# A change to a kernel

A Trainium2 kernel in Tile for eight cores. Each change is traced through the code before it is run; then its result is given, and at the end why.

## The inputs

From the reference program:

~~~python
D_MODEL = 1024
BATCH = 1
SEQ = 512
DEPTH = 2
GRID_W = 64
CTX_LEN = 256
RET_HEADS = 4
RET_DIM = 64
RET_W = RET_HEADS * RET_DIM
RET_CHUNK = 128
MLA_HEADS = 8
MLA_NOPE = 64
MLA_ROPE = 32
MLA_V = 64
MLA_Q_RANK = 256
MLA_KV_RANK = 128
MLA_W = MLA_HEADS * MLA_V
POOL_GROUPS = 4
POOL_WINDOWS = (2, 4, 8, 16)
POOL_W = D_MODEL - RET_W - MLA_W
POOL_GDIM = POOL_W // POOL_GROUPS
MIX_W = RET_W + MLA_W + POOL_W
IN_SIZES = (RET_W, RET_W, RET_W, RET_W, MLA_Q_RANK, MLA_KV_RANK, MLA_ROPE, POOL_W)
IN_W = sum(IN_SIZES)
D_FF = 4 * D_MODEL
Q_BLOCK = 128
ROPE_BASE = 10000.0
EPS = 1e-6
kernel_name = "hybrid_retention_mla_pool_dit"
_drawn_inputs = setup_float32
def setup_float32(seed: int = 0) -> dict:
    key = jax.random.key(0)
    ks = jax.random.split(key, 20)
    f32 = jnp.float32
    def nrm(k, shape, fan_in):
        return jax.random.normal(k, shape, f32) * (fan_in ** -0.5)
    def gain(k, shape):
        return 1.0 + 0.02 * jax.random.normal(k, shape, f32)
    base = 1.0 - 2.0 ** (-5.0 - jnp.arange(RET_HEADS, dtype=f32))
    logit = jnp.log(base) - jnp.log1p(-base)
    ret_decay_logit = jnp.broadcast_to(logit, (DEPTH, 2, RET_HEADS)) + 0.1 * jax.random.normal(ks[12], (DEPTH, 2, RET_HEADS), f32)
    return {
        "x": jax.random.normal(ks[0], (BATCH, SEQ, D_MODEL), f32),
        "c": jax.random.normal(ks[1], (BATCH, D_MODEL), f32),
        "ctx": jax.random.normal(ks[2], (BATCH, CTX_LEN, D_MODEL), f32),
        "c_ctx": jax.random.normal(ks[3], (D_MODEL,), f32),
        "w_ada": nrm(ks[4], (DEPTH, D_MODEL, 6 * D_MODEL), D_MODEL),
        "b_ada": 0.01 * jax.random.normal(ks[5], (DEPTH, 6 * D_MODEL), f32),
        "norm_mix": gain(ks[6], (DEPTH, D_MODEL)),
        "w_in": nrm(ks[7], (DEPTH, D_MODEL, IN_W), D_MODEL),
        "q_norm": gain(ks[8], (DEPTH, MLA_Q_RANK)),
        "w_uq": nrm(ks[9], (DEPTH, MLA_Q_RANK, MLA_HEADS * (MLA_NOPE + MLA_ROPE)), MLA_Q_RANK),
        "kv_norm": gain(ks[10], (DEPTH, MLA_KV_RANK)),
        "w_ukv": nrm(ks[11], (DEPTH, MLA_KV_RANK, MLA_HEADS * (MLA_NOPE + MLA_V)), MLA_KV_RANK),
        "ret_decay_logit": ret_decay_logit,
        "w_pool": nrm(ks[13], (DEPTH, POOL_GROUPS, POOL_GDIM, POOL_GDIM), POOL_GDIM),
        "pool_scale": 1.0 + 0.1 * jax.random.normal(ks[14], (DEPTH, POOL_W), f32),
        "w_out": nrm(ks[15], (DEPTH, MIX_W, D_MODEL), MIX_W),
        "norm_mlp": gain(ks[16], (DEPTH, D_MODEL)),
        "w_ff1": nrm(ks[17], (DEPTH, D_MODEL, D_FF), D_MODEL),
        "w_ff2": nrm(ks[18], (DEPTH, D_FF, D_MODEL), D_FF),
        "norm_final": gain(ks[19], (D_MODEL,)),
    }
def setup_float32(seed=0):
    import zlib
    import numpy as np
    out = dict(_drawn_inputs(seed))
    spreads = {}
    factors = {'norm_mix': 4.255, 'q_norm': 8.0, 'kv_norm': 8.0, 'norm_mlp': 2.839, 'norm_final': 2.899}
    for name, (base, spread) in spreads.items():
        noise = np.random.default_rng([zlib.crc32(name.encode()), seed]).standard_normal(out[name].shape)
        drawn = base * np.exp(spread * noise) if base else spread * noise
        out[name] = __import__('jax').numpy.asarray(drawn.astype(out[name].dtype))
    for name, factor in factors.items():
        out[name] = (out[name] * factor).astype(out[name].dtype)
    return out
def setup_inputs():
    return {k: jnp.asarray(v).astype(jnp.bfloat16) for k, v in setup_float32(0).items()}
~~~

## The kernel

This version passes the check below. Parts that the changes do not touch are left out, as marked.

~~~python
from contextlib import ExitStack
import numpy as np
import concourse.bass as bass
from concourse import mybir
from concourse.masks import make_identity
BF = mybir.dt.bfloat16
F32 = mybir.dt.float32
H16 = mybir.dt.float16
A = mybir.AluOpType
AF = mybir.ActivationFunctionType
X = mybir.AxisListType.X
EPS = 1e-6
def input_shard_spec():
    ax = ("core_a", "core_b", "hbm")
    return {
        "x": (None, ax, None),
        "ctx": (None, ax, None),
        "c": (None, ax),
        "c_ctx": (ax,),
        "w_ada": (None, ax, None),
        "w_ff1": (None, None, ax),
        "w_ff2": (None, ax, None),
    }
def _f16(a):
    return np.ascontiguousarray(a).astype(np.float16)
def _angles(dim):
    n = dim // 4
    inv = 10000.0 ** (-np.arange(n, dtype=np.float64) / n)
    t = np.arange(512)
    row, col = t // 64, t % 64
    return np.concatenate([row[:, None] * inv, col[:, None] * inv], axis=-1)
# ... lines 32 to 64 left out
def kernel(tc, ins, outs):
    nc = tc.nc
    t_fin, t_qk, t_q, t_kpe, t_perm, t_band = _tables()
    d_qk = nc.inline_tensor(t_qk, name="tab_qk")
    d_q = nc.inline_tensor(t_q, name="tab_q")
    d_kpe = nc.inline_tensor(t_kpe, name="tab_kpe")
    d_perm = nc.inline_tensor(t_perm, name="tab_perm")
    d_sel = nc.inline_tensor(_f16(t_fin[:, 0:240]), name="tab_sel")
    d_avg = nc.inline_tensor(np.ascontiguousarray(t_fin[:, 240:]), name="tab_avg")
    d_band = nc.inline_tensor(t_band, name="tab_band")
    base = np.zeros((8, 128, 2), np.float32)
    base[4:, :, 0] = 256.0
    base[4:, :, 1] = 128.0
    d_base = nc.inline_tensor(base, name="tab_base")
    es = ExitStack()
    sb = es.enter_context(tc.sbuf_pool(name="sb", bufs=1))
    psa = es.enter_context(tc.psum_pool(name="psa", bufs=2))
    psb = es.enter_context(tc.psum_pool(name="psb", bufs=4))
    V, S, T, G, SP = nc.vector, nc.scalar, nc.tensor, nc.gpsimd, nc.sync
    sync_dep = mybir.DependencyInfo(mybir.DependencyClass.Sync, mybir.DependencyReason.DATA)
    pid = nc.partition_id()
    hf = pid // 4
    hd = pid % 4
    def after(i, *deps):
        for d in deps:
            tc.add_manual_dep(i.ins, d.ins.name, sync_dep, reason="pace")
        return i
    WARM = {0: 1, 2: 1, 3: 5, 9: 2, 10: 2, 15: 1, 17: 1, 42: 2, 47: 1, 51: 9, 56: 7, 92: 2, 125: 7, 129: 6}
    nps = [0]
    def fill(t):
        for _ in range(WARM.get(nps[0], 0)):
            T.matmul(t[:, 0:512], lhsT=wz[:, 0:128], rhs=wz[:], start=True, stop=True)
        nps[0] += 1
        return t
    def pA():
        return fill(psa.tile([128, 1024], F32, name=f"pA{nps[0]}_", tag="A"))
    def pB():
        return fill(psb.tile([128, 512], F32, name=f"pB{nps[0]}_", tag="B"))
    def st(shape, dt, name, l=""):
        return sb.tile(shape, dt, name=f"{name}{l}", tag=name)
    es.enter_context(tc.manual_schedule())
    rows1 = sb.tile([128, 128], BF, name="rows1")
    rows2 = sb.tile([14, 128], BF, name="rows2")
    crow = sb.tile([2, 128], BF, name="crow")
    ada = sb.tile([128, 6144], BF, name="ada")
    xt = sb.tile([96, 1024], BF, name="xt")
    wAg = sb.tile([128, 8, 256], BF, name="wAg")
    wAc = sb.tile([128, 8, 416], BF, name="wAc")
    wB = sb.tile([128, 8, 256], BF, name="wB")
    wuq = sb.tile([128, 2, 128], BF, name="wuq")
    wukv = sb.tile([128, 128], BF, name="wukv")
    wout = sb.tile([128, 8, 1024], BF, name="wout")
    w1 = sb.tile([128, 8, 512], BF, name="w1")
    w2 = sb.tile([128, 4, 1024], BF, name="w2")
    tabqk = sb.tile([128, 1024], H16, name="tabqk")
    tabq = sb.tile([128, 512], H16, name="tabq")
    tabk = sb.tile([128, 64], H16, name="tabk")
    perm = sb.tile([128, 128], H16, name="perm")
    band = sb.tile([128, 1280], H16, name="band")
    hbase = sb.tile([128, 2], F32, name="hbase")
    dec = sb.tile([1, 16], BF, name="dec")
    pscale = sb.tile([128, 2], BF, name="pscale")
    wpool = sb.tile([64, 2, 64], BF, name="wpool")
    def win(l):
        return ins["w_in"][l].rearrange("(k p) n -> p k n", p=128)
    def load_wac(l, k0, k1):
        return SP.dma_start(out=wAc[:, k0:k1], in_=win(l)[:, k0:k1, 1024:1440])
    def load_wag(l):
        return SP.dma_start(out=wAg[:], in_=win(l)[:, :, 768:1024])
    def load_wb(l, c, src):
        return SP.dma_start(out=wB[:, :, c:c + 64], in_=win(l)[:, :, bass.ds(hd * 64 + src, 64)])
    def load_small(l):
        src = ins["w_uq"][l].rearrange("(k p) n -> p k n", p=128)
        a = SP.dma_start(out=wuq[:, :, 0:96], in_=src[:, :, bass.ds(pid * 96, 96)])
        b = SP.dma_start(out=wukv[:], in_=ins["w_ukv"][l, :, bass.ds(pid * 128, 128)])
        return a, b
    def load_wout(l, i):
        src = ins["w_out"][l]
        if i < 2:
            return SP.dma_start(out=wout[0:64, 4 * i:4 * i + 4, :], in_=src[256 + 256 * i:512 + 256 * i, :].rearrange("(r p) n -> p r n", p=64))
        off = hf * 768 if i == 2 else 768 - hf * 768
        return SP.dma_start(out=wout[64:128, 4 * i - 8:4 * i - 4, :], in_=src[bass.ds(off, 256), :].rearrange("(r p) n -> p r n", p=64))
    def load_w1(l, k0, k1):
        return SP.dma_start(out=w1[:, k0:k1, :], in_=ins["w_ff1"][l].rearrange("(k p) n -> p k n", p=128)[:, k0:k1, :])
    def load_w2(l, k0, k1):
        return SP.dma_start(out=w2[:, k0:k1, :], in_=ins["w_ff2"][l].rearrange("(k p) n -> p k n", p=128)[:, k0:k1, :])
    def load_ada(l, j0, j1):
        return SP.dma_start(out=ada[:, j0 * 1024:j1 * 1024], in_=ins["w_ada"][l, :, j0 * 1024:j1 * 1024])
    SP.dma_start(out=crow[0:1, :], in_=ins["c"][:, :])
    SP.dma_start(out=crow[1:2, :], in_=ins["c_ctx"][:].unsqueeze(0))
    load_ada(0, 0, 2)
    S.dma_start(out=xt[0:64, :], in_=ins["x"][0])
    S.dma_start(out=xt[64:96, :], in_=ins["ctx"][0])
    S.preload_act_table_set("natural_log_exp_and_others")
    SP.dma_start(out=hbase[:], in_=d_base[bass.ds(pid, 1)].rearrange("o p n -> (o p) n"))
    S.dma_start(out=dec[:], in_=ins["ret_decay_logit"][:, :, :].rearrange("l d h -> (l d h)").unsqueeze(0))
    SP.dma_start(out=rows1[0:96, :], in_=ins["b_ada"][:, :].rearrange("l (r p) -> (l r) p", p=128))
    SP.dma_start(out=rows1[96:112, :], in_=ins["norm_mix"][:, :].rearrange("l (r p) -> (l r) p", p=128))
    SP.dma_start(out=tabqk[:], in_=d_qk[:, :])
    load_wac(0, 0, 4)
    SP.dma_start(out=rows1[112:128, :], in_=ins["norm_mlp"][:, :].rearrange("l (r p) -> (l r) p", p=128))
    SP.dma_start(out=rows2[0:8, :], in_=ins["norm_final"][:].rearrange("(r p) -> r p", p=128))
    SP.dma_start(out=rows2[8:12, :], in_=ins["q_norm"][:, :].rearrange("l (r p) -> (l r) p", p=128))
    SP.dma_start(out=rows2[12:14, :], in_=ins["kv_norm"][:, :])
    ident = sb.tile([128, 128], BF, name="ident")
    make_identity(nc, ident[:])
    eps = sb.tile([128, 1], F32, name="eps")
    V.memset(eps[:], EPS)
    wz = sb.tile([128, 512], BF, name="wz")
    V.memset(wz[:], 0.0)
    ones = {}
    for n in (1024, 256, 128, 64):
        ones[n] = sb.tile([128, 128], BF, name=f"ones{n}")
        V.memset(ones[n][:], 1.0 / n)
    one_row = sb.tile([1, 128], BF, name="one_row")
    V.memset(one_row[:], 1.0)
    mxz = sb.tile([128, 6, 97], H16, name="mxz")
    vv = sb.tile([128, 6, 128], H16, name="vv")
    hL = sb.tile([128, 8, 512], H16, name="hL")
    hC = sb.tile([128, 8, 256], H16, name="hC")
    cL = sb.tile([128, 3, 512], H16, name="cL")
    cC = sb.tile([128, 3, 256], H16, name="cC")
    kf = sb.tile([128, 768], H16, name="kf")
    mixr = [sb.tile([128, 8, t], H16, name=f"mixr{t}") for t in (96, 64)]
    LATP = ((0, 3), (3, 6), (6, 8))
    CTXP = ((0, 4), (4, 8))
    ffrL = [sb.tile([128, 8, (b - a) * 64], H16, name=f"ffrL{a}") for a, b in LATP]
    ffrC = [sb.tile([128, 8, (b - a) * 32], H16, name=f"ffrC{a}") for a, b in CTXP]
    modg = [sb.tile([128, 8, n], F32, name=f"modg{i}") for i, n in enumerate((32, 64, 96))]
    ofin = [wout[:, j, :].rearrange("p (b c) -> p b c", b=8) for j in range(4)]
    shared = [hL[:], hC[:], cL[:], cC[:], kf[64:96], wout[:]] + [t[:] for t in mixr + ffrL + ffrC + modg]
    io = sb.tile([128, 1280], H16, name="io")
    G.iota(io[:, 0:1024].rearrange("p (a b) -> p a b", a=4), [[-128, 4], [1, 256]], base=0, channel_multiplier=-1, allow_small_or_imprecise_dtypes=True)
    G.iota(io[:, 1024:1280].rearrange("p (a b) -> p a b", a=2), [[-128, 2], [1, 128]], base=0, channel_multiplier=-1, allow_small_or_imprecise_dtypes=True)
    iof = sb.tile([128, 512], H16, name="iof")
    G.iota(iof[:].rearrange("p (a b) -> p a b", a=2), [[-128, 2], [1, 256]], base=256, channel_multiplier=-1, allow_small_or_imprecise_dtypes=True)
    iob = sb.tile([128, 512], H16, name="iob")
# ... lines 202 to 204 left out
    G.memset(vv[:, :, 64:128], 1.0)
    cc = es.enter_context(tc.collective(replica_groups=[list(range(8))], shared_outs=shared, sems=48))
    sems = list(cc.sems)
    def send(dst, src, repeat=None, rearrange=None, sync=None, sizes=None):
        s = sems.pop(0)
        inc = cc.remote_dma_broadcast_einops(dst, src, remote_sem=s, repeat=repeat, rearrange=rearrange, sizes=sizes)
        trig = cc.last_trigger
        cc.wait_inc(s, inc, acquire=[dst if sync is None else sync])
        return trig
    def send_tok(dst, src):
        n = dst.shape[2]
        return send(dst.rearrange("p k (r t) -> p k r t", r=8), src, repeat="R p k t -> S p k R t", sync=dst)
    pt = psb.tile([128, 144], BF, name="ptr", tag="B")
    T.transpose(pt[:, 142:144], crow[:], ident[0:2, 0:2])
    cT = sb.tile([128, 144], F32, name="cT")
    V.tensor_copy(cT[:, 142:144], pt[:, 142:144])
    nfin = cT[:, 128:136]
    sc = sb.tile([128, 2], F32, name="sc")
    S.activation(sc[:], cT[:, 142:144], AF.Exp, scale=-1.0)
    V.tensor_scalar(sc[:], sc[:], 1.0, None, A.add)
    V.reciprocal(sc[:], sc[:])
    scb = sb.tile([128, 2], H16, name="scb")
    V.tensor_tensor(scb[:], sc[:], cT[:, 142:144], A.mult)
    modf = [sb.tile([128, 6, 8, 2], F32, name=f"modf{l}") for l in range(2)]
    ms_inst = []
    def mods_send(j0, j1, dst):
        p = pB()
        n = (j1 - j0) * 16
        for m in range(j0 * 8, j1 * 8):
            o = (m - j0 * 8) * 2
            T.matmul(p[:, o:o + 2], lhsT=ada[:, m * 128:(m + 1) * 128], rhs=scb[:], start=True, stop=True)
        ms = st([128, n], F32, f"ms{n}")
        ms_inst.append(V.tensor_copy(ms[:], p[:, 0:n]))
        return send(dst[:], ms[:], repeat="R p f -> S p R f")
    def mods_recv(l, j0, j1, dst):
        n = (j1 - j0) * 16
        mv = modf[l][:, j0:j1].rearrange("p j k g -> p (j k g)")
        V.tensor_reduce(mv, dst[:].rearrange("p r c -> p c r"), axis=X, op=A.add)
        m3 = modf[l][:, j0:j1].rearrange("p j k g -> p (j k) g")
        bb = cT[:, 48 * l + j0 * 8:48 * l + j1 * 8].unsqueeze(2).to_broadcast([128, n // 2, 2])
        V.tensor_tensor(m3, m3, bb, A.add)
    def make_gain(l, j, c0, name):
        g = sb.tile([128, 8, 2], F32, name=name)
        nb = cT[:, c0:c0 + 8].unsqueeze(2).to_broadcast([128, 8, 2])
        V.scalar_tensor_tensor(g[:], modf[l][:, j], 1.0, nb, A.add, A.mult)
        return g
    TT = (64, 32)
    C0 = (0, 64)
    x = [sb.tile([128, 8, n], F32, name=f"x{n}") for n in TT]
    xg = [sb.tile([128, 8, n], F32, name=f"xg{n}") for n in TT]
    sq = [sb.tile([128, 8, n], BF, name=f"sq{n}") for n in TT]
    h = [sb.tile([128, 8, n], H16, name=f"h{n}") for n in TT]
    def build_lg():
        pd = pB()
        T.matmul(pd[:, 0:16], lhsT=one_row[:], rhs=dec[:], start=True, stop=True)
        V.tensor_copy(dsel[:].unsqueeze(2), pd[:, 0:16].rearrange("p (a h) -> p a h", h=4)[:, :, bass.ds(hd, 1)])
        S.activation(dab[:], dsel[:], AF.Abs)
        S.activation(dab[:], dab[:], AF.Exp, scale=-1.0)
        S.activation(dab[:], dab[:], AF.Ln, bias=1.0)
    def build_lg2():
        V.scalar_tensor_tensor(lg[:], dsel[:], 0.0, dab[:], A.min, A.subtract)
        V.tensor_scalar(nlg[:], lg[:], -1.0, None, A.mult)
        V.tensor_scalar(lgb[:], lg[:], hbase[:, 0:1], None, A.mult)
        lgb1 = lgb[:].rearrange("p (l d) -> p l d", d=2)[:, :, 1]
        V.tensor_scalar(lgb1, lgb1, -1.0, None, A.mult)
    dsel = sb.tile([128, 4], F32, name="dsel")
    dab = sb.tile([128, 4], F32, name="dab")
    lg = sb.tile([128, 4], F32, name="lg")
    nlg = sb.tile([128, 4], F32, name="nlg")
    lgb = sb.tile([128, 4], F32, name="lgb")
    dpos = sb.tile([128, 1280], H16, name="dpos")
    def build_pos(op, dst):
        for lo, hi, c in ((0, 1024, 0), (1024, 1280, 1)):
            V.tensor_scalar(dst[:, lo:hi], io[:, lo:hi], hbase[:, c:c + 1], 0.0, A.add, op)
    D = [sb.tile([128, 1792], H16, name="D")] * 2
    E1 = sb.tile([128, 1280], H16, name="E1")
    E2 = sb.tile([128, 1280], H16, name="E2")
    E3 = sb.tile([128, 1024], H16, name="E3")
    def decay_exp_a(l):
        n = 1280 if l == 0 else 1024
        S.activation(E1[:, 0:n], dpos[:, 0:n], AF.Exp, scale=lg[:, 2 * l:2 * l + 1])
        S.activation(E2[:, 0:n], io[:, 0:n], AF.Exp, scale=nlg[:, 2 * l + 1:2 * l + 2])
    def decay_exp_b(l):
        S.activation(E3[:, 0:512], iof[:], AF.Exp, scale=lg[:, 2 * l:2 * l + 1], bias=lgb[:, 2 * l:2 * l + 1])
        S.activation(E3[:, 512:1024], iob[:], AF.Exp, scale=lg[:, 2 * l + 1:2 * l + 2], bias=lgb[:, 2 * l + 1:2 * l + 2])
    def decay_mul(l):
        e = G
        e.tensor_tensor(D[l][:, 0:1024], E1[:, 0:1024], E2[:, 0:1024], A.mult)
        if l == 0:
            e.tensor_tensor(D[l][:, 1536:1792], E1[:, 1024:1280], E2[:, 1024:1280], A.mult)
    def decay_add(l):
        G.tensor_tensor(D[l][:, 1024:1536], E3[:, 0:512], E3[:, 512:1024], A.add)
    px = psb.tile([128, 8, 96], BF, name="px", tag="B")
    for k in range(8):
        T.transpose(px[:, k, :], xt[:, k * 128:(k + 1) * 128], ident[0:96, 0:96])
    for g in range(2):
        S.copy(x[g][:], px[:, :, C0[g]:C0[g] + TT[g]])
    for g in range(2):
        S.activation(sq[g][:], x[g][:], AF.Square)
    build_pos(A.max, dpos)
    mods_send(0, 2, modg[0])
    build_pos(A.min, io)
    build_lg()
    after(load_wac(0, 4, 8), ms_inst[0])
    load_wb(0, 0, 0)
    load_wb(0, 64, 256)
    SP.dma_start(out=tabk[64:128, :], in_=d_kpe[bass.ds(pid, 1)].rearrange("o p n -> (o p) n"))
    pn = pB()
    for g in range(2):
        for k in range(8):
            T.matmul(pn[:, C0[g]:C0[g] + TT[g]], lhsT=ones[1024][:], rhs=sq[g][:, k, :], start=k == 0, stop=k == 7)
    r0 = st([128, 96], F32, "rn")
    S.activation(r0[:], pn[:, 0:96], AF.Ln, bias=eps[:])
    S.activation(r0[:], r0[:], AF.Exp, scale=-0.5)
    build_lg2()
    T.transpose(pt[:, 0:128], rows1[:], ident[:])
    T.transpose(pt[:, 128:142], rows2[:], ident[0:14, 0:14])
    S.copy(cT[:, 0:142], pt[:, 0:142])
    for g in range(2):
        c = slice(C0[g], C0[g] + TT[g])
        V.tensor_tensor(xg[g][:], x[g][:], r0[:, c].unsqueeze(1).to_broadcast([128, 8, TT[g]]), A.mult)
    def norm_sq(g, k0, k1, gain, eng=None):
        S.activation(sq[g][:, k0:k1], x[g][:, k0:k1], AF.Square)
        (eng or V).tensor_tensor(xg[g][:, k0:k1], x[g][:, k0:k1], gain[:, k0:k1, g:g + 1].to_broadcast([128, k1 - k0, TT[g]]), A.mult)
    def norm_sum(pn, g, k0, k1, off=None):
        o = C0[g] if off is None else off
        for k in range(k0, k1):
            T.matmul(pn[:, o:o + TT[g]], lhsT=ones[1024][:], rhs=sq[g][:, k, :], start=k == 0, stop=k == 7)
    def norm_rstd(pn, g, off=None):
        o = C0[g] if off is None else off
        r = st([128, TT[g]], F32, f"rn{g}")
        S.activation(r[:], pn[:, o:o + TT[g]], AF.Ln, bias=eps[:])
        S.activation(r[:], r[:], AF.Exp, scale=-0.5)
        return r
    def norm_apply(r, g, k0, k1, shift):
        shp = [128, k1 - k0, TT[g]]
        V.tensor_tensor(xg[g][:, k0:k1], xg[g][:, k0:k1], r[:].unsqueeze(1).to_broadcast(shp), A.mult)
        V.tensor_tensor(h[g][:, k0:k1], xg[g][:, k0:k1], shift[:, k0:k1, g:g + 1].to_broadcast(shp), A.add)
        dst = (hL, hC)[g]
        return send_tok(dst[:, k0:k1], h[g][:, k0:k1])
    silug = sb.tile([128, 4, 96], H16, name="silug")
    def prep_weights(l):
        wk2 = st([128, 8, 64], BF, "wk2", l)
        V.tensor_copy(wk2[:, :, 0:32], wAc[:, :, 384:416])
        V.tensor_copy(wk2[:, :, 32:48], wAc[:, :, 400:416])
        V.tensor_copy(wk2[:, :, 48:64], wAc[:, :, 384:400])
        return wk2
    def prep_uq():
        V.tensor_copy(wuq[:, :, 96:112], wuq[:, :, 80:96])
        V.tensor_copy(wuq[:, :, 112:128], wuq[:, :, 64:80])
    def prep_vm(l):
        wvm = st([128, 8], F32, "wvm", l)
        V.tensor_reduce(wvm[:], wB[:, :, 128:192], axis=X, op=A.add)
        V.tensor_scalar(wvm[:], wvm[:], 1.0 / 64.0, None, A.mult)
        return wvm
    def prep_v(l, wvm, eng, mid=None):
        wvu = st([128, 8, 128], H16, "wvu", l)
        G.tensor_copy(wvu[:, :, 64:128], wB[:, :, 192:256])
        if mid:
            mid()
        eng.tensor_tensor(wvu[:, :, 0:64], wB[:, :, 128:192], wvm[:].unsqueeze(2).to_broadcast([128, 8, 64]), A.subtract)
        return wvu
    kt_inst = []
    wd = psa.tile([128, 1024], F32, name="wd", tag="A")
    def dum(n):
        for _ in range(n):
            T.matmul(wd[:, 0:512], lhsT=wz[:, 0:128], rhs=wz[:], start=True, stop=True)
    def own_mm(l, g, wk2):
        n = TT[g]
        ms = (2,) if l == 1 and g == 1 else (2, 0, 1)
# ... lines 375 to 385 left out
        for k in range(8):
            T.matmul(pk[0:64, 0:n], lhsT=wk2[:, k, :], rhs=h[g][:, k, :], start=k == 0, stop=k == 7)
        return n, ms, m0, sqc, pcv, pk
    def own_stage(l, g, wk2):
        return own_red(l, g, own_mm(l, g, wk2))
    def own_red(l, g, parts):
        n, ms, m0, sqc, pcv, pk = parts
# ... lines 393 to 405 left out
        q0 = 0 if m0 == 0 else 1
        S.activation(rc[:, q0:2], p2[:, 0:128].rearrange("p (m t) -> p m t", t=64)[:, q0:2, 0:n], AF.Ln, bias=eps[:])
        S.activation(rc[:, q0:2], rc[:, q0:2], AF.Exp, scale=-0.5)
        cn = st([128, 3, n], H16, f"cn{n}", l)
        for m in ms:
# ... lines 411 to 416 left out
    def gate_stage(l):
        pg = pB()
        for i in range(2):
            for g in range(2 - l):
                for k in range(8):
                    T.matmul(pg[:, i * 128 + C0[g]:i * 128 + C0[g] + TT[g]], lhsT=wAg[:, k, i * 128:i * 128 + 128], rhs=h[g][:, k, :], start=k == 0, stop=k == 7)
        Tq = 96 if l == 0 else 64
        pgv = pg[:, 0:256].rearrange("p (i t) -> p i t", t=128)[:, :, 0:Tq]
        sg_ = st([128, 2, 96], F32, "sg", l)
        sg = sg_[:, :, 0:Tq]
        S.activation(sg, pgv, AF.Exp, scale=-1.0)
        S.activation(sg, sg, AF.Ln, bias=1.0)
        S.activation(sg, sg, AF.Exp, scale=-1.0)
        sv = silug[64:128, :, 0:Tq].rearrange("p (i e) t -> p e i t", e=2)
        for e in range(2):
            V.tensor_tensor(sv[:, e], pgv[e * 64:e * 64 + 64], sg[e * 64:e * 64 + 64], A.mult)
# ... lines 433 to 435 left out
    def qk_lat(M, parts=((0, 8),), mid=None):
        l = M.l
        qk = pB()
        for i, (k0, k1) in enumerate(parts):
            if i:
                mid()
            for k in range(k0, k1):
                T.matmul(qk[:], lhsT=wB[:, k, 0:128], rhs=hL[:, k, :], start=k == 0, stop=k == 7)
        M.qks = st([128, 512], H16, "qks", l)
        S.copy(M.qks[:], qk[:])
        M.qh = st([64, 384], H16, "qh", l)
        M.kh = st([64, 768], H16, "kh", l)
    def qk_rope(M):
        pp = pB()
        T.matmul(pp[:], lhsT=perm[:], rhs=M.qks[:], start=True, stop=True)
        rt1 = st([128, 512], H16, "rt1", M.l)
        rt2 = st([128, 512], H16, "rt2", M.l)
        V.tensor_tensor(rt1[:], M.qks[:], tabqk[:, 0:512], A.mult)
        V.tensor_tensor(rt2[:], pp[:], tabqk[:, 512:1024], A.mult)
        V.tensor_tensor(M.qh[:, 0:256], rt1[0:64, bass.ds(hf * 256, 256)], rt2[0:64, bass.ds(hf * 256, 256)], A.add)
        V.tensor_tensor(M.kh[:, 0:512], rt1[64:128, :], rt2[64:128, :], A.add)
    def qk_ctx(M):
        qk = pB()
        for k in range(8):
            T.matmul(qk[:, 0:256], lhsT=wB[:, k, 0:128], rhs=hC[:, k, :], start=k == 0, stop=k == 7)
        S.copy(M.kh[:, 512:768], qk[64:128, 0:256])
        if M.l == 0:
            S.mul(M.qh[:, 256:384], qk[0:64, bass.ds(hf * 128, 128)], 0.125)
    def v_proj(M, t0, t1):
        vu = pB()
        for t in range(t0, t1):
            for k in range(8):
                lt = hL[:, k, t * 128:t * 128 + 128] if t < 4 else hC[:, k, t * 128 - 512:t * 128 - 384]
                T.matmul(vu[:, (t - t0) * 128:(t - t0) * 128 + 128], lhsT=lt, rhs=M.wvu[:, k, :], start=k == 0, stop=k == 7)
        S.copy(M.vus[:, t0:t1], vu[:, 0:(t1 - t0) * 128].rearrange("p (a b) -> p a b", b=128))
    def mla_lat(M):
        l = M.l
        qa = pB()
        for m in range(2):
            T.matmul(qa[:], lhsT=wuq[:, m, :], rhs=cL[:, m, :], start=m == 0, stop=m == 1)
        kn = pB()
        T.matmul(kn[0:64, :], lhsT=wukv[:, 0:64], rhs=cL[:, 2, :], start=True, stop=True)
        pv = pB()
        for t in range(4):
            T.matmul(pv[:, t * 64:t * 64 + 64], lhsT=cL[:, 2, t * 128:t * 128 + 128], rhs=wukv[:, 64:128], start=True, stop=True)
        M.qf = st([128, 768], H16, "qf", l)
        qt = st([128, 512], F32, "qt", l)
        S.mul(M.qf[0:64, 0:512], qa[0:64, :], qscale)
        V.tensor_tensor(qt[64:128, :], qa[64:128, :], tabq[64:128, :], A.mult)
        V.tensor_tensor(M.qf[64:96, 0:512], qt[64:96, :], qt[96:128, :], A.add)
        S.copy(kf[0:64, 0:512], kn[0:64, :])
        S.copy(vv[:, 0:4, 0:64], pv[:, 0:256].rearrange("p (a b) -> p a b", b=64))
    def mla_ctx(M):
        kn = pB()
        T.matmul(kn[0:64, 0:256], lhsT=wukv[:, 0:64], rhs=cC[:, 2, :], start=True, stop=True)
        S.copy(kf[0:64, 512:768], kn[0:64, 0:256])
        if M.l == 0:
            qa = pB()
            for m in range(2):
                T.matmul(qa[:, 0:256], lhsT=wuq[:, m, :], rhs=cC[:, m, :], start=m == 0, stop=m == 1)
            S.mul(M.qf[0:96, 512:768], qa[0:96, 0:256], qscale)
        pv = pB()
        for t in range(2):
            T.matmul(pv[:, t * 64:t * 64 + 64], lhsT=cC[:, 2, t * 128:t * 128 + 128], rhs=wukv[:, 64:128], start=True, stop=True)
        S.copy(vv[:, 4:6, 0:64], pv[:, 0:128].rearrange("p (a b) -> p a b", b=64))
    def pool_stage(M):
        l = M.l
        n = 384 if l == 0 else 256
        pp = pB()
        for t in range(4):
            T.matmul(pp[0:64, 0:256], lhsT=M.vus[:, t, 64:128], rhs=band[:, t * 256:t * 256 + 256], start=t == 0, stop=t == 3)
        if l == 0:
            for t in range(2):
                T.matmul(pp[0:64, 256:384], lhsT=M.vus[:, 4 + t, 64:128], rhs=band[:, 1024 + t * 128:1152 + t * 128], start=t == 0, stop=t == 1)
        pls = st([64, 384], H16, "pls", l)
        S.copy(pls[:, 0:n], pp[0:64, 0:n])
        M.pls = pls
    def pool_out(M):
        l = M.l
        n = 384 if l == 0 else 256
        py = pB()
        T.matmul(py[64:128, 0:n], lhsT=wpool[:, l, :], rhs=M.pls[:, 0:n], start=True, stop=True)
        V.tensor_scalar(M.mix[64:128, bass.ds(4 - hf * 4, 4), 0:64], py[64:128, 0:256].rearrange("p (r t) -> p r t", t=64), pscf[64:128, l:l + 1], None, A.mult)
        if l == 0:
            V.tensor_scalar(M.mix[64:128, bass.ds(4 - hf * 4, 4), 64:96], py[64:128, 256:384].rearrange("p (r t) -> p r t", t=32), pscf[64:128, l:l + 1], None, A.mult)
    def scores(M, t):
        s = pA()
        lq = M.qf[0:96, t * 128:t * 128 + 128]
        if t < 4:
            T.matmul(s[:, 0:512], lhsT=lq, rhs=kf[0:96, 0:512], start=True, stop=True)
            T.matmul(s[:, 512:768], lhsT=lq, rhs=kf[0:96, 512:768], start=True, stop=True)
        else:
            T.matmul(s[:, 0:256], lhsT=lq, rhs=kf[0:96, 512:768], start=True, stop=True)
        n = 768 if t < 4 else 256
        V.tensor_reduce(mxz[:, t, 96:97], s[:, 0:n], axis=X, op=A.max)
    def max_row(M, i):
        p = pB()
        for u in range(2):
            T.matmul(p[0:97, u * 128:u * 128 + 128], lhsT=mxz[:, 2 * i + u, :], rhs=ident[:], start=True, stop=True)
        S.mul(M.qf[96:97, i * 256:i * 256 + 256], p[96:97, 0:256], -1.0)
    def probs(M, i, jp):
        p = pB()
        for u in range(2):
            j = 2 * jp + u
            T.matmul(p[:, u * 256:u * 256 + 256], lhsT=kf[0:97, j * 128:j * 128 + 128], rhs=M.qf[0:97, i * 256:i * 256 + 256], start=True, stop=True)
        pv = p[:].rearrange("p (u q) -> p u q", u=2)
        if i < 2:
            S.activation(M.PT[i][:, 2 * jp:2 * jp + 2, :], pv, AF.Exp)
        else:
            S.activation(M.PTc[:], pv, AF.Exp)
    def pv_mm(M, i):
        po = M.pos[i] = (pA() if i < 2 else pB())[:, 0:256]
        if i < 2:
            for t in range(6):
                T.matmul(po, lhsT=vv[:, t, :], rhs=M.PT[i][:, t, :], start=t == 0, stop=t == 5)
        else:
            for t in range(2):
                T.matmul(po, lhsT=vv[:, 4 + t, :], rhs=M.PTc[:, t, :], start=t == 0, stop=t == 1)
    def pv_out(M, i):
        po = M.pos[i]
        rl = M.rl[i][64:128, :]
        S.activation(rl, po[64:128], AF.Ln)
        S.activation(rl, rl, AF.Exp, scale=-1.0)
        if i < 2:
            dst, n = M.mix[0:64, 4 * i:4 * i + 4, 0:64], 64
        else:
            dst, n = M.mix[0:64, :, 64:96], 32
        V.tensor_tensor(dst, po[0:64].rearrange("p (r t) -> p r t", t=n), rl.rearrange("p (r t) -> p r t", t=n), A.mult)
    def ret_scores(M, i):
        s = pB()
        if i < 3:
            for u in range(2):
                t = 2 * i + u
                T.matmul(s[:, u * 256:u * 256 + 256], lhsT=M.kh[:, t * 128:t * 128 + 128], rhs=M.qh[:, 0:256], start=True, stop=True)
            V.tensor_tensor(M.SA[:, i * 512:i * 512 + 512], s[:], D[M.l][:, i * 512:i * 512 + 512], A.mult)
        else:
            for u in range(2):
                T.matmul(s[:, u * 128:u * 128 + 128], lhsT=M.kh[:, 512 + u * 128:640 + u * 128], rhs=M.qh[:, 256:384], start=True, stop=True)
            V.tensor_tensor(M.SA[:, 1536:1792], s[:, 0:256], D[M.l][:, 1536:1792], A.mult)
    def ret_pv(M):
        L0 = M.l == 0
        M.pr = pr = pB()
        for t in range(6):
            T.matmul(pr[64:128, 0:256], lhsT=M.vus[:, t, 0:64], rhs=M.SA[:, t * 256:t * 256 + 256], start=t == 0, stop=t == 5)
        if L0:
            for t in range(2):
                T.matmul(pr[64:128, 256:384], lhsT=M.vus[:, 4 + t, 0:64], rhs=M.SA[:, 1536 + t * 128:1664 + t * 128], start=t == 0, stop=t == 1)
        n = 384 if L0 else 256
        M.sqr = st([128, 384], BF, "sqr", M.l)
        S.activation(M.sqr[64:128, 0:n], pr[64:128, 0:n], AF.Square)
    def ret_out(M):
        L0 = M.l == 0
        n = 384 if L0 else 256
        pw = pB()
        T.matmul(pw[64:128, 0:n], lhsT=ones[64][64:128, 0:64], rhs=M.sqr[64:128, 0:n], start=True, stop=True)
        rr = st([128, 384], F32, "rr", M.l)
        S.activation(rr[64:128, 0:n], pw[64:128, 0:n], AF.Ln, bias=eps[64:128])
        S.activation(rr[64:128, 0:n], rr[64:128, 0:n], AF.Exp, scale=-0.5)
        mix, pr = M.mix, M.pr
        V.tensor_tensor(mix[64:128, bass.ds(hf * 4, 4), 0:64], pr[64:128, 0:256].rearrange("p (r t) -> p r t", t=64), rr[64:128, 0:256].rearrange("p (r t) -> p r t", t=64), A.mult)
        if L0:
            V.tensor_tensor(mix[64:128, bass.ds(hf * 4, 4), 64:96], pr[64:128, 256:384].rearrange("p (r t) -> p r t", t=32), rr[64:128, 256:384].rearrange("p (r t) -> p r t", t=32), A.mult)
    def new_mix(l):
        M = Mix()
        M.l = l
        M.pos = {}
        M.mix = st([128, 8, 96 if l == 0 else 64], H16, f"mix{l}")
        M.vus = st([128, 6, 128], H16, "vus", l)
        M.PT = [st([128, 6, 256], H16, f"PT{i}", l) for i in range(2)]
        M.PTc = st([128, 2, 256], H16, "PTc", l) if l == 0 else None
        M.SA = st([128, 1792], H16, "SA", l)
        M.rl = [st([128, 256], F32, f"rl{i}", l) for i in range(3 - l)]
        return M
    def attend0(M, mods_a, mods_b):
        scores(M, 0)
        scores(M, 1)
        gate_stage(0)
        ret_scores(M, 0)
        v_proj(M, 0, 2)
        v_proj(M, 2, 4)
        max_row(M, 0)
        scores(M, 2)
        ret_scores(M, 1)
        qk_ctx(M)
        for jp in range(3):
            probs(M, 0, jp)
        scores(M, 3)
        v_proj(M, 4, 6)
        ret_scores(M, 2)
        ret_scores(M, 3)
        max_row(M, 1)
        scores(M, 4)
        scores(M, 5)
        for jp in range(3):
            probs(M, 1, jp)
        max_row(M, 2)
        ret_pv(M)
        mods_a()
        pool_stage(M)
        pv_mm(M, 0)
        probs(M, 2, 2)
        ret_out(M)
        pv_out(M, 0)
        pv_mm(M, 1)
        pool_out(M)
        pv_mm(M, 2)
        pv_out(M, 1)
        pv_out(M, 2)
        trig = send(mixr[0][:], M.mix[:], rearrange="R p S f -> S p R f")
        return trig, mods_b()
    def attend1(M):
        scores(M, 0)
        scores(M, 1)
        qk_ctx(M)
        max_row(M, 0)
        scores(M, 2)
        for jp in range(3):
            probs(M, 0, jp)
        scores(M, 3)
        ret_scores(M, 0)
        v_proj(M, 4, 6)
        max_row(M, 1)
        ret_scores(M, 1)
        for jp in range(3):
            probs(M, 1, jp)
        ret_scores(M, 2)
        pool_stage(M)
        pv_mm(M, 0)
        ret_pv(M)
        pv_out(M, 0)
        pool_out(M)
        pv_mm(M, 1)
        ret_out(M)
        pv_out(M, 1)
        return send(mixr[1][:], M.mix[:], rearrange="R p S f -> S p R f")
    def out_proj(l, gain2):
        L0 = l == 0
        Tq = 96 if L0 else 64
        gs = (0, 1) if L0 else (0,)
        mr = mixr[l]
        V.tensor_tensor(mr[64:128, bass.ds(hf * 4, 4), :], mr[64:128, bass.ds(hf * 4, 4), :], silug[64:128, :, 0:Tq], A.mult)
        pn = pA()
        def tail(mp):
            for g in gs:
                norm_sq(g, 2 * mp, 2 * mp + 2, gain2, G if mp < 3 else V)
                norm_sum(pn, g, 2 * mp, 2 * mp + 2, off=512 * g)
        for mp in range(4):
            po = pB()
            for u in range(2):
                m = 2 * mp + u
                for r in range(8):
                    T.matmul(po[:, u * 128:u * 128 + Tq], lhsT=wout[:, r, m * 128:m * 128 + 128], rhs=mr[:, r, :], start=r == 0, stop=r == 7)
            for g in gs:
                for u in range(2):
                    m = 2 * mp + u
                    V.scalar_tensor_tensor(x[g][:, m], po[:, u * 128 + C0[g]:u * 128 + C0[g] + TT[g]], modf[l][:, 2, m, g:g + 1], x[g][:, m], A.mult, A.add)
            if mp:
                tail(mp - 1)
        tail(3)
        r = norm_rstd(pn, 0)
        sh = modf[l][:, 3]
        for k in range(0, 8, 2):
            norm_apply(r, 0, k, k + 2, sh)
        if L0:
            r = norm_rstd(pn, 1, off=512)
            norm_apply(r, 1, 0, 8, sh)
    def relu2(act, m, c, p):
        S.activation(act[:, m, c], p, AF.Relu, scale=1.0 / 16.0)
        V.tensor_tensor(act[:, m, c], act[:, m, c], act[:, m, c], A.mult)
    def w1_piece(act, m, g):
        p = pB()
        n, src, c = (512, hL, slice(0, 512)) if g == 0 else (256, hC, slice(512, 768))
        for k in range(8):
            T.matmul(p[:, 0:n], lhsT=w1[:, k, m * 128:m * 128 + 128], rhs=src[:, k, :], start=k == 0, stop=k == 7)
        relu2(act, m, c, p[:, 0:n])
    def w1_lat(act):
        pa = pA()
        for k in range(8):
            for m in range(2):
                T.matmul(pa[:, m * 512:m * 512 + 512], lhsT=w1[:, k, m * 128:m * 128 + 128], rhs=hL[:, k, :], start=k == 0, stop=k == 7)
        for m in range(2):
            relu2(act, m, slice(0, 512), pa[:, m * 512:m * 512 + 512])
        w1_piece(act, 2, 0)
        w1_piece(act, 3, 0)
    def w2_piece(rhs, n, m, dst, scale, alt):
        p = pB()
        for k in range(4):
            T.matmul(p[:, 0:n], lhsT=w2[:, k, m * 128:m * 128 + 128], rhs=rhs(k), start=k == 0, stop=k == 3)
        pv = p[:, 0:n].rearrange("p (r t) -> p r t", r=8)
        if alt:
            V.tensor_scalar(dst, pv, scale, None, A.mult)
        else:
            S.activation(dst, pv, AF.Copy, scale=scale)
    def ff_send(dst, src):
        return send(dst, src.rearrange("p r m t -> p r (m t)"), rearrange="R p S f -> S p R f")
    def ff_reduce(fr, g, a, b, n, tok):
        pz = pA()
        for r in range(8):
            T.matmul(pz[:, 0:(b - a) * n], lhsT=ident[:], rhs=fr[:, r, :], start=r == 0, stop=r == 7)
        xv = x[g][:, a:b, tok:tok + n]
        V.tensor_tensor(xv, pz[:, 0:(b - a) * n].rearrange("p (m t) -> p m t", t=n), xv, A.add)
    def scale2(l):
        g2s = st([128, 8, 2], F32, "g2s", l)
        V.tensor_scalar(g2s[:], modf[l][:, 5], 256.0, None, A.mult)
        return g2s
    def ffn0(g2s, wk2):
# ... lines 742 to 744 left out
        M = new_mix(1)
        M.wvu = prep_v(1, prep_vm(1), V)
# ... lines 747 to 749 left out
        w1_piece(act, 0, 1)
        mods_recv(1, 0, 6, modg[2])
        gain = make_gain(1, 1, 104, "gain1_1")
        gain_2 = make_gain(1, 4, 120, "gain2_1")
# ... lines 754 to 756 left out
        for m in range(8):
            a, b = LATP[pi]
            w2_piece(lambda k: act[:, k, 0:512], 512, m, fsL[pi][:, :, m - a], g2s[:, m, 0:1], m % 2)
            if m == b - 1:
                trig_l = ff_send(ffrL[pi][:], fsL[pi][:])
                pi += 1
        after(load_wout(1, 0), trig_l)
        load_wout(1, 1)
        cin = lambda k: act[:, k, 512:768]
        def ctx_w2(m):
            q = m // 4
            w2_piece(cin, 256, m, fsC[q][:, :, m - 4 * q], g2s[:, m, 1:2], False)
            if m % 4 == 3:
                ff_send(ffrC[q][:], fsC[q][:])
# ... lines 771 to 791 left out
        for m in range(4, 8):
            ctx_w2(m)
        own_stage(1, 0, wk2)
        ff_reduce(ffrC[0], 1, 0, 4, 32, 0)
        norm_sq(1, 0, 4, gain)
        def mid():
            ff_reduce(ffrC[1], 1, 4, 8, 32, 0)
            norm_sum(pn, 1, 0, 4)
            norm_sq(1, 4, 8, gain)
# ... lines 801 to 803 left out
        norm_apply(r, 1, 0, 8, sh)
        mla_lat(M)
        trig = own_stage(1, 1, wk2)
        qk_rope(M)
        gate_stage(1)
        v_proj(M, 0, 2)
        v_proj(M, 2, 4)
        return M, trig, gain_2
    def ffn1():
        act = st([128, 4, 768], H16, "act", 1)
        def flip_a(src, name):
            tmp = sb.tile([128, 8, 16], F32, name=f"{name}f")
            V.tensor_copy(tmp[:], src)
            return tmp
        def flip_b(tmp, name):
            p = pB()
            T.transpose(p[:, 0:128], tmp[:].rearrange("p k t -> p (k t)"), ident32[:])
            dst = sb.tile([128, 128], F32, name=name)
            S.copy(dst[:], p[:, 0:128])
            return dst
        fsrc = [(x[0][:, :, 16 * j:16 * j + 16], f"xt{j}") for j in range(4)]
        fsrc += [(g2r[:].unsqueeze(2).to_broadcast([128, 8, 16]), "g2t"), (nfin.unsqueeze(2).to_broadcast([128, 8, 16]), "nft")]
        ftmp = [flip_a(*f) for f in fsrc]
        def relu1(m, p):
            av = act[:, m, 0:512]
            S.activation(av.rearrange("p (j s t) -> p s j t", j=4, s=8), p.rearrange("p (s j t) -> p s j t", s=8, j=4), AF.Relu, scale=1.0 / 16.0)
            V.tensor_tensor(av, av, av, A.mult)
        pa = pA()
# ... lines 832 to 843 left out
        fs = [sb.tile([128, 1024], H16, name=f"fsF{j}", tag=("fsL0", "fsL3", "fsL6", "fsC0")[j]) for j in range(4)]
        fr = [t[:].rearrange("p r f -> p (r f)")[:, 0:1024] for t in (ffrL[0], ffrL[1], ffrL[2], ffrC[0])]
        zs = {}
        def w2t(j, hh):
            p = pB()
            for k in range(4):
                T.matmul(p[:], lhsT=act[:, k, j * 128:j * 128 + 128], rhs=w2[:, k, hh * 512:hh * 512 + 512], start=k == 0, stop=k == 3)
            if hh == 0:
                S.copy(fs[j][:, 0:512], p[:])
            else:
                V.tensor_copy(fs[j][:, 512:1024], p[:])
                send(fr[j], fs[j][:], rearrange="R (S t) f -> S (R t) f", sizes={"t": 16})
# ... lines 856 to 868 left out
        def fin(j):
            z = pA()
            T.matmul(z[:, 0:1], lhsT=avg[:], rhs=zs[j][:], start=True, stop=True)
            r = st([128, 1], F32, f"rf{j}")
            S.activation(r[:], z[:, 0:1], AF.Ln, bias=eps[:])
            S.activation(r[:], r[:], AF.Exp, scale=-0.5)
            fo = st([128, 128], BF, f"fo{j}")
            V.tensor_scalar(fo[:], xt_[j][:], r[:], None, A.mult)
            send(ofin[j], fo[:], repeat="R (b t) c -> S (R t) b c", sizes={"t": 16})
# ... lines 878 to 880 left out
        w2t(1, 1)
        w2t(2, 0)
        red(0)
        w2t(2, 1)
        fin(0)
        w2t(3, 0)
        red(1)
        w2t(3, 1)
        fin(1)
        red(2)
        fin(2)
        red(3)
        fin(3)
        ov = outs[0][0].rearrange("(r j t) n -> j r t n", j=4, t=16)
        for j in range(4):
            eng = SP if j % 2 == 0 else S
            eng.dma_start(out=ov[j], in_=wout[:, j, :])
    pscf = sb.tile([128, 2], F32, name="pscf")
    mods_recv(0, 0, 2, modg[0])
    gain1 = make_gain(0, 1, 96, "gain1_0")
    trig_h = None
    for k0, k1, g in ((0, 4, 0), (4, 8, 0), (0, 8, 1)):
        shp = [128, k1 - k0, TT[g]]
        V.tensor_tensor(xg[g][:, k0:k1], xg[g][:, k0:k1], gain1[:, k0:k1, g:g + 1].to_broadcast(shp), A.mult)
        V.tensor_tensor(h[g][:, k0:k1], xg[g][:, k0:k1], modf[0][:, 0, k0:k1, g:g + 1].to_broadcast(shp), A.add)
        if g == 0:
            t_ = send_tok(hL[:, k0:k1], h[0][:, k0:k1])
            trig_h = trig_h or t_
    decay_exp_a(0)
    decay_mul(0)
    wk2 = prep_weights(0)
    after(load_small(0)[0], trig_h)
    SP.dma_start(out=tabq[64:128, :], in_=d_q[:, :])
    SP.dma_start(out=perm[:], in_=d_perm[:, :])
    trig_c = own_stage(0, 0, wk2)
    own_stage(0, 1, wk2)
    send_tok(hC[:], h[1][:])
    after(load_wb(0, 128, 512), trig_c)
    load_wb(0, 192, 1440)
    load_wag(0)
    prep_uq()
    M = new_mix(0)
    decay_exp_b(0)
    decay_add(0)
    qk_lat(M)
    qk_rope(M)
    mla_lat(M)
    M.wvu = prep_v(0, prep_vm(0), G)
    mla_ctx(M)
    load_ada(0, 2, 4)
    load_ada(0, 4, 6)
    SP.dma_start(out=band[:], in_=d_band[bass.ds(pid, 1)].rearrange("o p n -> (o p) n"))
    for l in range(2):
        SP.dma_start(out=pscale[64:128, l:l + 1], in_=ins["pool_scale"][l, bass.ds(hd * 64, 64)].unsqueeze(1))
        SP.dma_start(out=wpool[:, l, :], in_=ins["w_pool"][l, bass.ds(hd, 1)].rearrange("o p n -> (o p) n"))
    for i in range(4):
        load_wout(0, i)
    load_wac(1, 0, 8)
    sel = sb.tile([128, 240], H16, name="sel")
    avg = sb.tile([128, 128], F32, name="avg")
    ident32 = sb.tile([128, 128], F32, name="ident32")
    def mods_a():
        V.tensor_copy(pscf[64:128, :], pscale[64:128, :])
        mods_send(2, 6, modg[1])
        for k in range(2):
            load_w1(0, 4 * k, 4 * k + 4)
    def mods_b():
        mods_recv(0, 2, 6, modg[1])
        return make_gain(0, 4, 112, "gain2_0")
    trig_mix, gain2 = attend0(M, mods_a, mods_b)
    after(load_ada(1, 0, 6), trig_mix)
    load_small(1)
    load_wb(1, 0, 0)
    load_wb(1, 64, 256)
    load_wb(1, 128, 512)
    load_wb(1, 192, 1440)
    load_wag(1)
    out_proj(0, gain2)
    trig_h2 = cc.last_trigger
    mods_send(0, 6, modg[2])
    after(load_w2(0, 0, 2), trig_h2)
    SP.dma_start(out=sel[:], in_=d_sel[:, :])
    SP.dma_start(out=avg[:], in_=d_avg[:, :])
    G.tensor_copy(ident32[:], ident[:])
    load_w2(0, 2, 4)
    wk2 = prep_weights(1)
    prep_uq()
    M, trig, gain2 = ffn0(scale2(0), wk2)
    after(load_w1(1, 0, 8), trig)
    load_wout(1, 2)
    load_wout(1, 3)
    load_w2(1, 0, 4)
    mla_ctx(M)
    attend1(M)
    g2r = sb.tile([128, 8], F32, name="g2r")
    V.tensor_scalar(g2r[:], modf[1][:, 5, :, 0], 256.0, None, A.mult)
    out_proj(1, gain2)
    ffn1()
    es.close()
~~~

## The check

Each version is built for the chip and then run in the instruction-level simulator with its race detector on. The run must end, and the outputs must be finite and agree with the reference within bounds. A version can fail by a data race, a semaphore race, a deadlock, NaN or inf, wrong values, a read of memory that it has not written, or a refusal by the build. The simulator fills memory that was never written with NaN and refuses most reads of bytes that still belong to an earlier tile. Tile gives a tile its slot at its first write; tiles of one tag take their slots in the order in which the code first writes them, while other ready work may be reordered; a deadlock over slots is found when the kernel is built. The race detector takes semaphore waits and drains, with what follows from them, as order. Queue order serves between TensorE's matmuls and transposes, except in the row-tile case below; on another engine it does not order a compute instruction's write after an earlier compute instruction's read, whatever the distance. It also counts as data races, when nothing orders them, two engines on one PSUM bank and 32-partition quadrant, reads included; two matmuls from different row tiles of one tiling mode into one bank and quadrant; and two Pool instructions in which different Q7 cores both read or both write the same 16 partitions, the cores being counted from each operand's start partition. A wait on an engine's compute instruction covers its earlier compute instructions. Most reads of SBUF or PSUM bytes last written under another tensor's name are refused, padding included.

## Change 1, to the kernel above

~~~diff
--- before.py
+++ after.py
@@ -89,7 +89,7 @@
         for d in deps:
             tc.add_manual_dep(i.ins, d.ins.name, sync_dep, reason="pace")
         return i
-    WARM = {0: 1, 2: 1, 3: 5, 9: 2, 10: 2, 15: 1, 17: 1, 42: 2, 47: 1, 51: 9, 56: 7, 92: 2, 125: 7, 129: 6}
+    WARM = {0: 1, 3: 5, 9: 2, 15: 1, 17: 1, 51: 9, 56: 7, 92: 2, 125: 7, 129: 6}
     nps = [0]
     def fill(t):
         for _ in range(WARM.get(nps[0], 0)):
@@ -156,12 +156,12 @@
     S.dma_start(out=xt[0:64, :], in_=ins["x"][0])
     S.dma_start(out=xt[64:96, :], in_=ins["ctx"][0])
     S.preload_act_table_set("natural_log_exp_and_others")
+    SP.dma_start(out=tabqk[:], in_=d_qk[:, :])
+    S.dma_start(out=dec[:], in_=ins["ret_decay_logit"][:, :, :].rearrange("l d h -> (l d h)").unsqueeze(0))
     SP.dma_start(out=hbase[:], in_=d_base[bass.ds(pid, 1)].rearrange("o p n -> (o p) n"))
-    S.dma_start(out=dec[:], in_=ins["ret_decay_logit"][:, :, :].rearrange("l d h -> (l d h)").unsqueeze(0))
+    load_wac(0, 0, 4)
     SP.dma_start(out=rows1[0:96, :], in_=ins["b_ada"][:, :].rearrange("l (r p) -> (l r) p", p=128))
     SP.dma_start(out=rows1[96:112, :], in_=ins["norm_mix"][:, :].rearrange("l (r p) -> (l r) p", p=128))
-    SP.dma_start(out=tabqk[:], in_=d_qk[:, :])
-    load_wac(0, 0, 4)
     SP.dma_start(out=rows1[112:128, :], in_=ins["norm_mlp"][:, :].rearrange("l (r p) -> (l r) p", p=128))
     SP.dma_start(out=rows2[0:8, :], in_=ins["norm_final"][:].rearrange("(r p) -> r p", p=128))
     SP.dma_start(out=rows2[8:12, :], in_=ins["q_norm"][:, :].rearrange("l (r p) -> (l r) p", p=128))
@@ -301,10 +301,11 @@
         S.copy(x[g][:], px[:, :, C0[g]:C0[g] + TT[g]])
     for g in range(2):
         S.activation(sq[g][:], x[g][:], AF.Square)
+    mods_send(0, 2, modg[0])
+    build_lg()
     build_pos(A.max, dpos)
-    mods_send(0, 2, modg[0])
     build_pos(A.min, io)
-    build_lg()
+    build_lg2()
     after(load_wac(0, 4, 8), ms_inst[0])
     load_wb(0, 0, 0)
     load_wb(0, 64, 256)
@@ -316,7 +317,6 @@
     r0 = st([128, 96], F32, "rn")
     S.activation(r0[:], pn[:, 0:96], AF.Ln, bias=eps[:])
     S.activation(r0[:], r0[:], AF.Exp, scale=-0.5)
-    build_lg2()
     T.transpose(pt[:, 0:128], rows1[:], ident[:])
     T.transpose(pt[:, 128:142], rows2[:], ident[0:14, 0:14])
     S.copy(cT[:, 0:142], pt[:, 0:142])
@@ -554,8 +554,7 @@
     def pv_out(M, i):
         po = M.pos[i]
         rl = M.rl[i][64:128, :]
-        S.activation(rl, po[64:128], AF.Ln)
-        S.activation(rl, rl, AF.Exp, scale=-1.0)
+        V.reciprocal(rl, po[64:128])
         if i < 2:
             dst, n = M.mix[0:64, 4 * i:4 * i + 4, 0:64], 64
         else:
@@ -612,14 +611,13 @@
         gate_stage(0)
         ret_scores(M, 0)
         v_proj(M, 0, 2)
-        v_proj(M, 2, 4)
         max_row(M, 0)
         scores(M, 2)
-        ret_scores(M, 1)
-        qk_ctx(M)
+        v_proj(M, 2, 4)
         for jp in range(3):
             probs(M, 0, jp)
         scores(M, 3)
+        ret_scores(M, 1)
         v_proj(M, 4, 6)
         ret_scores(M, 2)
         ret_scores(M, 3)
@@ -630,16 +628,16 @@
             probs(M, 1, jp)
         max_row(M, 2)
         ret_pv(M)
-        mods_a()
-        pool_stage(M)
         pv_mm(M, 0)
         probs(M, 2, 2)
+        pv_out(M, 0)
+        pool_stage(M)
         ret_out(M)
-        pv_out(M, 0)
         pv_mm(M, 1)
+        pv_out(M, 1)
+        pv_mm(M, 2)
         pool_out(M)
-        pv_mm(M, 2)
-        pv_out(M, 1)
+        mods_a()
         pv_out(M, 2)
         trig = send(mixr[0][:], M.mix[:], rearrange="R p S f -> S p R f")
         return trig, mods_b()
@@ -903,12 +901,13 @@
         shp = [128, k1 - k0, TT[g]]
         V.tensor_tensor(xg[g][:, k0:k1], xg[g][:, k0:k1], gain1[:, k0:k1, g:g + 1].to_broadcast(shp), A.mult)
         V.tensor_tensor(h[g][:, k0:k1], xg[g][:, k0:k1], modf[0][:, 0, k0:k1, g:g + 1].to_broadcast(shp), A.add)
+        if k0 == 4:
+            wk2 = prep_weights(0)
         if g == 0:
             t_ = send_tok(hL[:, k0:k1], h[0][:, k0:k1])
             trig_h = trig_h or t_
     decay_exp_a(0)
     decay_mul(0)
-    wk2 = prep_weights(0)
     after(load_small(0)[0], trig_h)
     SP.dma_start(out=tabq[64:128, :], in_=d_q[:, :])
     SP.dma_start(out=perm[:], in_=d_perm[:, :])
@@ -923,9 +922,10 @@
     decay_exp_b(0)
     decay_add(0)
     qk_lat(M)
+    mla_lat(M)
     qk_rope(M)
-    mla_lat(M)
     M.wvu = prep_v(0, prep_vm(0), G)
+    qk_ctx(M)
     mla_ctx(M)
     load_ada(0, 2, 4)
     load_ada(0, 4, 6)
@@ -949,16 +949,16 @@
         return make_gain(0, 4, 112, "gain2_0")
     trig_mix, gain2 = attend0(M, mods_a, mods_b)
     after(load_ada(1, 0, 6), trig_mix)
+    out_proj(0, gain2)
+    trig_h2 = cc.last_trigger
+    mods_send(0, 6, modg[2])
+    after(load_wb(1, 128, 512), trig_h2)
+    load_wb(1, 192, 1440)
+    load_w2(0, 0, 2)
     load_small(1)
     load_wb(1, 0, 0)
     load_wb(1, 64, 256)
-    load_wb(1, 128, 512)
-    load_wb(1, 192, 1440)
     load_wag(1)
-    out_proj(0, gain2)
-    trig_h2 = cc.last_trigger
-    mods_send(0, 6, modg[2])
-    after(load_w2(0, 0, 2), trig_h2)
     SP.dma_start(out=sel[:], in_=d_sel[:, :])
     SP.dma_start(out=avg[:], in_=d_avg[:, :])
     G.tensor_copy(ident32[:], ident[:])
~~~

### Trace

1. Hunks in the diff's order.
- `WARM` loses entries 2, 10, 42 and 47: fewer dummy matmuls from `wz` into columns 0:512 of some tag A or B tiles.
- Early DMAs: `tabqk`, `hbase`, `load_wac(0, 0, 4)` and the `rows1` loads change order on the SP queue; `dec` keeps its place on the S queue.
- Before the first norm: `mods_send`, `build_lg`, two `build_pos` and `build_lg2` change order; one tag B tile each for the first two.
- `pv_out`: `V.reciprocal(rl, po[64:128])` replaces two ScalarE activations.
- `attend0`: `v_proj(M, 2, 4)` and `ret_scores(M, 1)` move down and `qk_ctx` leaves. In the tail, `pool_stage`, `ret_out`, `pv_out`, `pool_out` and `mods_a` are permuted.
- `prep_weights(0)` moves into the `k0 == 4` trip.
- `mla_lat` goes before `qk_rope`, and `qk_ctx` before `mla_ctx`.
- Layer 1 weight loads move below `out_proj(0, gain2)`, and the pacing edge moves from `load_w2` to `load_wb(1, 128, 512)`.

2. `WARM`. Did a removed fill supply bytes that a reader needs? Index 0 is the tile of `mods_send(0, 2)`, 1 is `pd`, 2 is `pn`. For `pn`, the matmuls write columns 0:64 and 64:96, and the reader takes `pn[:, 0:96]`. All 96 columns are written with `start=k == 0`, so index 2 loses nothing. The later indices pass through `own_mm`, which is partly left out, so their numbering cannot be completed. The printed consumers write what they read: `max_row` writes two 128-column pieces and reads 0:256; `qk_ctx` writes and reads 0:256. No dependence shows in printed code.

3. Early DMAs. Each destination is its own tile and the contents do not depend on queue order. The readers (`build_pos` and `build_lg2` for `hbase`, `build_lg` for `dec`) stand later in the code. Closed by the semaphore waits Tile adds for the accesses to each tile.

4. `build_lg` before `build_pos`. `build_lg` writes `dsel` and `dab`; `build_lg2` reads both and writes `lg`, `nlg`, `lgb`, reading `hbase[:, 0:1]`. In the new order `build_lg2()` still follows `build_lg()`. `build_pos(A.max, dpos)` still precedes the in-place `build_pos(A.min, io)`, so `dpos` is formed from the original `io`. Tag B first writes remain `pt`, `px`, `mods_send`'s `p`, `pd`, `pn`. `pt` stays live until `S.copy(cT[:, 0:142], ...)`, but `px` ends with the two `S.copy(x[g][:], ...)`, so `pn` can have that slot. No cycle.

5. `V.reciprocal(rl, po[64:128])`. Input is fp32 PSUM at partitions 64 to 127, output fp32 SBUF at the same partitions. The Trainium skill's PSUM page lets VectorE read PSUM, and only one input is there. The value is the sum over `vv[:, t, 64:128]`, set to 1.0 by `G.memset`. It sums exponentials of scores shifted by the row maximum through `max_row`, hence positive. The final multiply keeps one PSUM and one SBUF input. Values agree with exp(-ln).

6. `attend0`, first half. `ret_scores(M, 1)` reads `kh[:, 256:512]` from `qk_rope` and `D` columns 512:1024 from `decay_mul(0)`; both precede. `ret_scores(M, 2)` reads `kh[:, 512:768]`; does `qk_ctx` still write it earlier? It now runs after `qk_lat` has set `M.kh` and `M.qh`, and `send_tok(hC[:], h[1][:])` precedes. So the bytes are there. `v_proj(M, 0, 2)`, `(2, 4)`, `(4, 6)` all precede `ret_pv`, which reads `vus` 0 to 5.

7. Tail of `attend0`, slots. Tag B: `pr` lives from `ret_pv` to `ret_out`; beside it come `probs(2, 2)`, `pp`, `pw`. After `ret_out`, `pr` is free; then `po` of `pv_mm(M, 2)`, `py` and the `p` of `mods_send(2, 6)`: three live of four. Tag A: `pv_out(M, 0)` comes before `pv_mm(M, 1)`, so even one slot serves. No deadlock over slots here.

8. Tail, data. `pool_out(M)` reads `M.pls`, written by `pool_stage`, and `wpool`, loaded before `attend0`. It also reads `pscf[64:128, l:l + 1]` as the per-partition scalar. Who writes `pscf`? It is allocated by `pscf = sb.tile([128, 2], F32, name="pscf")`, which writes nothing. The only printed write is `V.tensor_copy(pscf[64:128, :], pscale[64:128, :])`, inside `mods_a`. The old order was `mods_a()`, `pool_stage(M)`, ..., `pool_out(M)`. The new order is `pv_mm(M, 2)`, `pool_out(M)`, `mods_a()`.

9. Can that write nevertheless come first? `tc.manual_schedule()` is entered, and dependencies follow the code: the read in `pool_out` is traced before the copy, so the copy becomes a write after a read and must wait for it. For l = 0 the first trip is `V.tensor_scalar(M.mix[64:128, bass.ds(4 - hf * 4, 4), 0:64], ..., pscf[64:128, 0:1], ...)`. On each of the eight cores, partitions 64 to 127 of `pscf` have no earlier writer. Tile gives `pscf` its slot at first write, so the read even precedes that. The load of `pscale` does not help: it is another tile. Finding: a read of never-written bytes on every schedule. If it were carried on, NaN would enter `mix` and be sent through `mixr[0]`.

10. Hidden lines. The gaps before this point stand in the iota setup, `own_mm`, `own_red` and around `gate_stage`; none is guessed at. The printed writer in `mods_a` is the only one named for `pscf`.

11. Remaining places. `prep_weights(0)` at `k0 == 4` runs once and reads `wAc[:, :, 384:416]`, filled by both `load_wac(0, ...)` calls issued earlier; `own_stage(0, 0, wk2)` follows. `mla_lat` before `qk_rope` reads `cL`, `wuq` after `prep_uq()`, and `tabq`, all earlier. The layer 1 `load_wb` calls write `wB` after its layer 0 readers in the code. `load_small(1)` stands before the second `prep_uq()`, and `load_wb(1, ...)` before the `prep_v(1, ...)` of `ffn0`. `trig_h2` is set before `after(load_wb(1, 128, 512), trig_h2)`.

12. Remote reuse. Layer 0's later write to `hL` follows receipt of `mixr[0]`, and each core's `mix` depends on `vus`, `kh` and `qh`, thus on its reads of `hL` and `hC`. That chain survives the reordering.

13. Weighing: every printed place but one closes. The fault in steps 8 and 9 does not depend on timing and is met in layer 0's first `pool_out`. The expected first failure is the refused read of unwritten `pscf`, ahead of any NaN in an output. A refusal at build for a tile read without a slot would concern the same line, but the read itself is the fault.

Verdict before the run: it reads memory that it has not written, or goes out of bounds (chance of passing: 3 in 100).

### Result

The version read memory that it had not written, or went out of bounds.

~~~text
concourse.bass_interp.WorkerFailure: Worker process crashed during simulation: 1 (exit code 1), 2 (exit code 1), 3 (exit code 1), 4 (exit code 1), 5 (exit code 1), 6 (exit code 1), 7 (exit code 1), 8 (exit code 1)
Worker 1 raised RuntimeError: Attempt to read data for sbuf tensor pscf_309 (id: 82) accessed memory that's uninitialized
(The other workers' errors are in this exception's `raised`, and on stderr.)
~~~

## Trying a fix

Steps 8 and 9 found it: the message's `pscf_309` is the tile `pscf`. Its only printed write stood in `mods_a`, which the new tail calls after `pool_out(M)`. The repair needs that copy ahead of the first `pool_out(M)`; the moved `mods_a()` can stay.

~~~diff
--- before.py
+++ after.py
@@ -637,4 +637,5 @@
         pv_out(M, 1)
         pv_mm(M, 2)
+        V.tensor_copy(pscf[64:128, :], pscale[64:128, :])
         pool_out(M)
         mods_a()
@@ -941,5 +942,4 @@
     ident32 = sb.tile([128, 128], F32, name="ident32")
     def mods_a():
-        V.tensor_copy(pscf[64:128, :], pscale[64:128, :])
         mods_send(2, 6, modg[1])
         for k in range(2):
~~~

The copy writes partitions 64 to 127 of both columns before either layer's `pool_out` reads one. Its source `pscale` is loaded before `attend0`, and those loads need nothing from the tail, so the wait closes no cycle. No tile or PSUM slot is added. What remains is a fault the early stop hid, in the reordered slots, the moved weight loads or left-out lines; the printed places show none, so passing is likely. Chance of passing: 89 in 100.

The patched version passed the check.

The run confirms that the copy ahead of `pool_out(M)` ends the refused read and that nothing behind it fails the check; the patched version was not run on a chip. The patch cures the fault: layer 0 now scales by the data of `pscale`. It keeps the moved `mods_a()` and gives up no other part of the change. The copy could also stand just before the `attend0` call (not run).

## Why change 1 failed

The check refuses most reads of unwritten memory, this one among them. Allocating a tile by `sb.tile` writes nothing, and a dependency on a later copy can only make that copy wait for the read; it cannot feed it. Before the change, only the position of `mods_a()` ahead of `pool_out(M)` protected the read. A chip would be harmed too, by the code: layer 0's pool output would be scaled by whatever bytes lay there (not run).

The trace in hindsight. The forecast was right. Steps 8 and 9 decided it.

Step 10 is false in "The gaps before this point stand in the iota setup, `own_mm`, `own_red` and around `gate_stage`": `# ... lines 32 to 64 left out` also stands before it, ahead of `kernel`, where no `pscf` exists yet. Step 3 is false in "Each destination is its own tile": the two `rows1` loads named in step 1 share one tile, on rows 0 to 95 and 96 to 111, which do not overlap, so its conclusion stands.

The result settles step 13's doubt: the program built, and the refusal came in simulation. The NaN in step 9 was not reached in the run. Step 2's later fill indices rested on left-out lines; the patched version keeps the changed `WARM`, so they did not break the check.

To carry over. When a helper that bundles several actions is moved later, list every tile it writes and find each one's first reader; here `mods_a` also filled `pscf` for `pool_out`.
